# Eight early gate/up units with first products parked in DRAM, and a reordered Winograd schedule for the down projection

A Trainium2 kernel in Tile, reviewed for correctness before it was run.

## The reference

~~~python
import jax, jax.numpy as jnp
from jax import lax
import numpy as np
D_MODEL = 1024
BATCH = 1
SEQ = 1024
DEPTH = 1
GRID_W = 64
Q_BLOCK = 128
ROPE_THETA = 10000.0
EPS = 1e-6
MLA_HEADS = 8
MLA_NOPE_DIM = 64
MLA_ROPE_DIM = 32
MLA_V_DIM = 64
Q_LORA_RANK = 256
KV_LORA_RANK = 128
GQA_HEADS = 8
GQA_KV_HEADS = 2
GQA_HEAD_DIM = 64
IN_COLS = (Q_LORA_RANK, KV_LORA_RANK, MLA_ROPE_DIM,
           GQA_HEADS * GQA_HEAD_DIM, GQA_KV_HEADS * GQA_HEAD_DIM, GQA_KV_HEADS * GQA_HEAD_DIM)
D_IN = sum(IN_COLS)
MLA_OUT = MLA_HEADS * MLA_V_DIM
GQA_OUT = GQA_HEADS * GQA_HEAD_DIM
D_MIX = MLA_OUT + GQA_OUT
D_FF = 2816
N_MOD = 9
kernel_name = "hybrid_mla_gqa_macaron_adaln_encoder"
def rms_norm(x, g):
    xf = x.astype(jnp.float32)
    y = xf * lax.rsqrt(jnp.mean(xf * xf, axis=-1, keepdims=True) + EPS)
    return (y * g.astype(jnp.float32)).astype(x.dtype)
def modulate(h, shift, scale):
    return h * (1 + scale[:, None, :]) + shift[:, None, :]
def swiglu(h, w_gu, w_down):
    a, b = jnp.split(h @ w_gu, 2, axis=-1)
    return (jax.nn.silu(a) * b) @ w_down
def axial_angles(seq_len, dim):
    rows = seq_len // GRID_W
    row = jnp.repeat(jnp.arange(rows), GRID_W).astype(jnp.float32)
    col = jnp.tile(jnp.arange(GRID_W), rows).astype(jnp.float32)
    axis_dim = dim // 2
    inv_freq = ROPE_THETA ** (-(jnp.arange(axis_dim // 2, dtype=jnp.float32) * 2.0 / axis_dim))
    return row[:, None] * inv_freq[None, :], col[:, None] * inv_freq[None, :]
def rotate(x, ang):
    xf = x.astype(jnp.float32)
    x1, x2 = jnp.split(xf, 2, axis=-1)
    cos = jnp.cos(ang)[None, :, None, :]
    sin = jnp.sin(ang)[None, :, None, :]
    return jnp.concatenate([x1 * cos - x2 * sin, x1 * sin + x2 * cos], axis=-1).astype(x.dtype)
def axial_rope(x):
    seq_len, dim = x.shape[1], x.shape[-1]
    ang_row, ang_col = axial_angles(seq_len, dim)
    half = dim // 2
    return jnp.concatenate([rotate(x[..., :half], ang_row), rotate(x[..., half:], ang_col)], axis=-1)
def blocked_attention(q, k, v, scale):
    B, S, Hk, G, dk = q.shape
    nb = S // Q_BLOCK
    qb = q.reshape(B, nb, Q_BLOCK, Hk, G, dk).transpose(1, 0, 2, 3, 4, 5)
    def one_block(qi):
        s = jnp.einsum('bqhgd,bshd->bhgqs', qi, k).astype(jnp.float32) * scale
        p = jax.nn.softmax(s, axis=-1).astype(v.dtype)
        return jnp.einsum('bhgqs,bshe->bqhge', p, v)
    o = lax.map(one_block, qb)
    return o.transpose(1, 0, 2, 3, 4, 5).reshape(B, S, Hk * G * v.shape[-1])
def mla_group(q_lat, kv_lat, k_rope, g_q_lat, w_uq, g_kv_lat, w_ukv):
    B, S, _ = q_lat.shape
    q = (rms_norm(q_lat, g_q_lat) @ w_uq).reshape(B, S, MLA_HEADS, MLA_NOPE_DIM + MLA_ROPE_DIM)
    q_nope, q_pe = q[..., :MLA_NOPE_DIM], q[..., MLA_NOPE_DIM:]
    kv = (rms_norm(kv_lat, g_kv_lat) @ w_ukv).reshape(B, S, MLA_HEADS, MLA_NOPE_DIM + MLA_V_DIM)
    k_nope, v = kv[..., :MLA_NOPE_DIM], kv[..., MLA_NOPE_DIM:]
    q_pe = axial_rope(q_pe)
    k_pe = axial_rope(k_rope.reshape(B, S, 1, MLA_ROPE_DIM))
    q_full = jnp.concatenate([q_nope, q_pe], axis=-1)[:, :, :, None, :]
    k_full = jnp.concatenate([k_nope, jnp.broadcast_to(k_pe, (B, S, MLA_HEADS, MLA_ROPE_DIM))], axis=-1)
    return blocked_attention(q_full, k_full, v, (MLA_NOPE_DIM + MLA_ROPE_DIM) ** -0.5)
def gqa_group(q_in, k_in, v_in, g_qhead, g_khead):
    B, S, _ = q_in.shape
    q = axial_rope(rms_norm(q_in.reshape(B, S, GQA_HEADS, GQA_HEAD_DIM), g_qhead))
    k = axial_rope(rms_norm(k_in.reshape(B, S, GQA_KV_HEADS, GQA_HEAD_DIM), g_khead))
    v = v_in.reshape(B, S, GQA_KV_HEADS, GQA_HEAD_DIM)
    q = q.reshape(B, S, GQA_KV_HEADS, GQA_HEADS // GQA_KV_HEADS, GQA_HEAD_DIM)
    return blocked_attention(q, k, v, GQA_HEAD_DIM ** -0.5)
def setup_inputs(seed: int = 0) -> dict:
    key = jax.random.key(seed)
    ks = jax.random.split(key, 24)
    D, L = D_MODEL, DEPTH
    def w(k, shape, fan_in, mult=1.0):
        return jax.random.normal(k, shape, jnp.float32) * (fan_in ** -0.5) * mult
    def gain(k, shape):
        return 1.0 + 0.02 * jax.random.normal(k, shape, jnp.float32)
    return {
        "x": jax.random.normal(ks[0], (BATCH, SEQ, D), jnp.float32),
        "c": jax.random.normal(ks[1], (BATCH, D), jnp.float32),
        "w_ada": w(ks[2], (L, D, N_MOD * D), D, 0.5),
        "b_ada": 0.02 * jax.random.normal(ks[3], (L, N_MOD * D), jnp.float32),
        "g_ffn1": gain(ks[4], (L, D)),
        "w1_gu": w(ks[5], (L, D, 2 * D_FF), D),
        "w1_down": w(ks[6], (L, D_FF, D), D_FF),
        "g_mix": gain(ks[7], (L, D)),
        "w_in": w(ks[8], (L, D, D_IN), D),
        "g_q_lat": gain(ks[9], (L, Q_LORA_RANK)),
        "w_uq": w(ks[10], (L, Q_LORA_RANK, MLA_HEADS * (MLA_NOPE_DIM + MLA_ROPE_DIM)), Q_LORA_RANK),
        "g_kv_lat": gain(ks[11], (L, KV_LORA_RANK)),
        "w_ukv": w(ks[12], (L, KV_LORA_RANK, MLA_HEADS * (MLA_NOPE_DIM + MLA_V_DIM)), KV_LORA_RANK),
        "g_qhead": gain(ks[13], (L, GQA_HEAD_DIM)),
        "g_khead": gain(ks[14], (L, GQA_HEAD_DIM)),
        "g_out_mla": gain(ks[15], (L, MLA_OUT)),
        "g_out_gqa": gain(ks[16], (L, GQA_OUT)),
        "w_out": w(ks[17], (L, D_MIX, D), D_MIX),
        "g_ffn2": gain(ks[18], (L, D)),
        "w2_gu": w(ks[19], (L, D, 2 * D_FF), D),
        "w2_down": w(ks[20], (L, D_FF, D), D_FF),
        "g_final": gain(ks[21], (D,)),
    }
def reference(x, c, w_ada, b_ada, g_ffn1, w1_gu, w1_down, g_mix, w_in, g_q_lat, w_uq,
              g_kv_lat, w_ukv, g_qhead, g_khead, g_out_mla, g_out_gqa, w_out,
              g_ffn2, w2_gu, w2_down, g_final):
    offs = [int(o) for o in np.cumsum(IN_COLS)[:-1]]
    c_act = jax.nn.silu(c)
    for l in range(DEPTH):
        mod = c_act @ w_ada[l] + b_ada[l]
        (sh_f1, sc_f1, gt_f1, sh_m, sc_m, gt_m, sh_f2, sc_f2, gt_f2) = jnp.split(mod, N_MOD, axis=-1)
        h = modulate(rms_norm(x, g_ffn1[l]), sh_f1, sc_f1)
        x = x + 0.5 * gt_f1[:, None, :] * swiglu(h, w1_gu[l], w1_down[l])
        h = modulate(rms_norm(x, g_mix[l]), sh_m, sc_m)
        z = h @ w_in[l]
        q_lat, kv_lat, k_rope, q_g, k_g, v_g = jnp.split(z, offs, axis=-1)
        o_mla = mla_group(q_lat, kv_lat, k_rope, g_q_lat[l], w_uq[l], g_kv_lat[l], w_ukv[l])
        o_gqa = gqa_group(q_g, k_g, v_g, g_qhead[l], g_khead[l])
        o = jnp.concatenate([rms_norm(o_mla, g_out_mla[l]), rms_norm(o_gqa, g_out_gqa[l])], axis=-1)
        x = x + gt_m[:, None, :] * (o @ w_out[l])
        h = modulate(rms_norm(x, g_ffn2[l]), sh_f2, sc_f2)
        x = x + 0.5 * gt_f2[:, None, :] * swiglu(h, w2_gu[l], w2_down[l])
    return rms_norm(x, g_final)
_drawn_inputs = setup_inputs
def setup_inputs(seed=0):
    import zlib
    import numpy as np
    out = dict(_drawn_inputs(seed))
    spreads = {}
    factors = {'g_ffn1': 8.0,
     'g_mix': 8.0,
     'g_q_lat': 8.0,
     'g_kv_lat': 8.0,
     'g_qhead': 8.0,
     'g_khead': 8.0,
     'g_out_mla': 64.0,
     'g_out_gqa': 64.0,
     'g_ffn2': 22.379,
     'g_final': 7.561}
    for name, (base, spread) in spreads.items():
        noise = np.random.default_rng([zlib.crc32(name.encode()), seed]).standard_normal(out[name].shape)
        drawn = base * np.exp(spread * noise) if base else spread * noise
        out[name] = __import__('jax').numpy.asarray(drawn.astype(out[name].dtype))
    for name, factor in factors.items():
        out[name] = (out[name] * factor).astype(out[name].dtype)
    return out
~~~

## The kernel before

This version passed the check below.

Parts that the change does not touch are left out, as marked.

~~~python
from contextlib import ExitStack
import numpy as np
import concourse.bass as bass
import concourse.tile as tile
from concourse import mybir
from concourse.masks import make_identity
from concourse._compat import with_exitstack
F32 = mybir.dt.float32
BF16 = mybir.dt.bfloat16
F32R = mybir.dt.float32r
AF = mybir.ActivationFunctionType
ALU = mybir.AluOpType
AX = mybir.AxisListType
PSUM = bass.MemoryType.PSUM
DRAM = bass.MemoryType.DRAM
P = 128
D = 1024
S = 1024
KT = D // P
NT = S // P
FF = 2816
NF = FF // P
H = 8
EPS = 1e-6
RING = 9
RAWB = 2
NE = 4
TAIL = 3
YQ, YQ2, YL = 0, 1, 0
QB = 1
BN = 1
FS = 2
MLA_SCALE = 96.0 ** -0.5
GQA_SCALE = 0.125
def f32(ap):
    return ap.bitcast(F32)
class Stream:
    def __init__(self, nc, rawp, ring):
        self.nc, self.ring = nc, ring
        self.raw_pools = {"raw": (lambda: rawp.tile([P, 2048], F32, tag="raw", name="raw"), RAWB)}
# ... lines 41 to 45 left out
        self.raws, self.units = {}, {}
    def add(self, src, steps, raw="raw"):
        for st in steps:
            if isinstance(st, tuple):
                self.where[st[0]] = len(self.specs)
        self.specs.append((src, steps, raw))
    def _dma_ahead(self):
        while self.n_dma < min(self.hold, len(self.specs)):
            srcs, _, kind = self.specs[self.n_dma]
            many = isinstance(srcs, list)
            raws = []
            need = sum(1 for s in srcs if not isinstance(s, tuple)) if many else 1
            alloc, bufs = self.raw_pools[kind]
            if self.raw_live.get(kind, 0) + need > bufs:
                return
            for src in srcs if many else [srcs]:
                if isinstance(src, tuple):
                    self.nc.sync.dma_start(src[0](), src[1])
# ... lines 64 to 71 left out
                self.nc.sync.dma_start(dst, src)
                raws.append(raw[:, 0:n])
            self.raws[self.n_dma] = raws if many else raws[0]
            self.raw_live[kind] = self.raw_live.get(kind, 0) + need
            self.n_dma += 1
    def split(self, key, ap):
        nc, n = self.nc, ap.shape[1]
        hi = self.ring.tile([P, 512], F32R, tag="uh", name="uh")
        lo = self.ring.tile([P, 512], F32R, tag="ul", name="ul")
# ... lines 81 to 101 left out
    def _next_is_block(self):
        return isinstance(self.specs[self.i][1][self.j], tuple)
    def pump(self, n=2):
        while n and self.i < min(self.hold_step, len(self.specs)):
            if self._next_is_block() and self.live >= RING:
# ... lines 107 to 128 left out
class Background:
    def __init__(self):
        self.gens = []
    def spawn(self, gen):
        self.gens.append(gen)
        return gen
    def step(self):
        for g in list(self.gens):
            if next(g, self) is self:
                self.gens.remove(g)
    def finish(self, *which):
        while any(g in self.gens for g in which) if which else self.gens:
            self.step()
@with_exitstack
def encoder_layer(ctx: ExitStack, tc: tile.TileContext, a: dict, out: bass.AP):
    nc = tc.nc
    const = ctx.enter_context(tc.tile_pool(name="const", bufs=1))
    ring = ctx.enter_context(tc.tile_pool(name="ring", bufs=RING))
    rawp = ctx.enter_context(tc.tile_pool(name="rawp", bufs=RAWB, side="right"))
    tmp = ctx.enter_context(tc.tile_pool(name="tmp", bufs=6, side="right"))
    sm = ctx.enter_context(tc.tile_pool(name="sm", bufs=4, side="right"))
    sp = ctx.enter_context(tc.tile_pool(name="sp", bufs=4, side="right"))
    dram = ctx.enter_context(tc.tile_pool(name="dram", bufs=1, space=DRAM))
    st = Stream(nc, rawp, ring)
    st.raw_pools["graw"] = (lambda: t2("graw"), 2)
    bg = Background()
    def tick(n=2):
        bg.step()
        st.pump(n)
        ada_ticks[0] += 1
        if ada_ticks[0] % 2 == 0:
            ada.pump(1)
    t4pool = {}
    def t4(name, dt=F32):
        pool, bufs = t4pool["p"]
        return pool.tile([P, 1024], dt, tag="t4", name=name, bufs=bufs)
    def t2(name, dt=F32):
        return tmp.tile([P, 512], dt, tag="t2", name=name, bufs=6)
    def small(n, name):
        return sm.tile([P, 16], F32, tag="small", name=name, bufs=18)[:, 0:n]
    def mm3(o, ah, al, bh, bl, start, stop):
        nc.tensor.matmul(o, ah, bh, start=start, stop=False)
        nc.tensor.matmul(o, ah, bl, start=False, stop=False)
        nc.tensor.matmul(o, al, bh, start=False, stop=stop)
    def inv_rms(ss, dims, r):
        v = small(ss.shape[1], "v")
        if isinstance(dims, int):
            nc.vector.tensor_scalar(v, ss, 1.0 / dims, EPS, op0=ALU.mult, op1=ALU.add)
        else:
            for i, d in enumerate(dims):
                nc.vector.tensor_scalar(v[:, i:i + 1], ss[:, i:i + 1], 1.0 / d, EPS, op0=ALU.mult, op1=ALU.add)
        nc.gpsimd.tensor_tensor(r, v, neghalf[:, 0:ss.shape[1]], op=ALU.pow)
    NROW = 35
    ident = const.tile([P, P], F32, name="ident")
    make_identity(nc, ident)
    ones = const.tile([P, P], F32, name="ones")
    nc.vector.memset(ones, 1.0)
    neghalf = const.tile([P, 16], F32, name="neghalf")
    nc.vector.memset(neghalf, -0.5)
    cols = const.tile([P, NROW], F32, name="cols")
    C_GF1, C_GM, C_GF2, C_GQ, C_GKV = 8, 16, 24, 32, 34
    cact = const.tile([P, KT], F32, name="cact")
    xd = dram.tile([S, D], F32, name="xd")
    xd2 = dram.tile([S, D], F32, name="xd2")
    g_d = {nm: dram.tile([P, NF // 2, 512], F32, name=f"g_{nm}") for nm in ("A11", "A12", "A22", "S1", "S2", "S3", "S4")}
    ge_d = dram.tile([NE // 2, P, 512], F32, name="ge_d")
    gd = dram.tile([3, D], F32, name="gd")
    qn_d = dram.tile([2, 4, P, S], F32, name="qn_d")
    qp_d = dram.tile([2, 2, P, S], F32, name="qp_d")
    kn_d = dram.tile([2, 4, P, S], F32, name="kn_d")
    kp_d = dram.tile([2, 32, S], F32, name="kp_d")
    qg_d = dram.tile([2, 4, P, S], F32, name="qg_d")
    kg_d = dram.tile([2, P, S], F32, name="kg_d")
    v_d = dram.tile([H, P, NT, P], F32, name="v_d")
    vg_d = dram.tile([2, P, NT, P], F32, name="vg_d")
    modA = [const.tile([P, KT], F32, name=f"modA{i}") for i in range(3)]
    modB = [const.tile([P, KT], F32, name=f"modB{i}") for i in range(3)]
    p0p = ctx.enter_context(tc.tile_pool(name="p0", bufs=3, space=PSUM))
    p2p = ctx.enter_context(tc.tile_pool(name="p2", bufs=2, space=PSUM))
    p1p = ctx.enter_context(tc.tile_pool(name="p1", bufs=1, space=PSUM))
    BUT_ONE = ("0", "0", "0", "2", "2")
    SIX = ("0", "0", "0", "1", "2 low", "2 low")
    ALL_BANKS, PAIRS, SINGLES = ("0", "0", "0", "1", "2", "2"), ("2", "2"), ("0",)
# ... lines 212 to 214 left out
    def ps2():
        return p2p.tile([P, 1024], F32, tag="ps2", name="ps2")
    def ps1():
        if banks["pair"] is not None:
            p = banks["pair"][:, 512:1024]
            banks["pair"] = None
# ... lines 221 to 228 left out
        return (p0p if kind == "0" else p1p).tile([P, 512], F32, tag="ps1", name="ps1")
# ... lines 230 to 234 left out
    def ada_use(blk, kt):
        def use(raw):
            if kt == 0:
                if accs:
                    bg.finish()
                accs[blk] = t4("acc")
                nc.gpsimd.memset(accs[blk], 0.0)
                nc.sync.dma_start(accs[blk][0:1, :], a["b_ada"][blk:blk + 1, :])
            acc = accs[blk]
            nc.vector.scalar_tensor_tensor(out=acc, in0=raw, scalar=cact[:, kt:kt + 1], in1=acc,
                                           op0=ALU.mult, op1=ALU.add)
# ... lines 246 to 276 left out
    def sumsq(xt, ss):
        junk = tmp.tile([P, D], BF16, tag="t2", name="junk", bufs=6)[:, 0:xt.shape[1]]
        nc.scalar.activation(junk, xt, AF.Square, accum_out=ss)
    def norm_gen(t, xt, i, hTh=None, hTl=None, hf=None):
        ss = small(1, "ss")
        sumsq(xt, ss)
# ... lines 283 to 305 left out
    def alloc_hT(pool):
        hTh = [pool.tile([P, KT, 512], F32R, tag=f"hTh{c}", name=f"hTh{c}") for c in range(2)]
        hTl = [pool.tile([P, KT, 512], F32R, tag=f"hTl{c}", name=f"hTl{c}") for c in range(2)]
        return hTh, hTl
    def gated_add(x, p, gate):
        y = t2("gy")[:, 0:x.shape[1]]
        nc.vector.tensor_tensor(y, p, gate, op=ALU.mult)
        nc.vector.tensor_tensor(x, x, y, op=ALU.add)
    def bcast_row(pool, src, name):
        r = pool.tile([P, src.shape[0]], F32, name=name, bufs=1)
        nc.sync.dma_start(r, src.partition_broadcast(P))
        return r
    NU = NF
    def first_spec(i, fp):
        src = a[f"w{i}_gu"][fp, :, :, 0:1024].rearrange("e p c -> p e c")
        return src, [((i, 2 * fp + e, nm), slice(e * 1024 + o, e * 1024 + o + 512), None)
                     for nm, o in (("A11", 0), ("A12", 512)) for e in range(2)]
    def unit_specs(i, u, early):
        src = a[f"w{i}_gu"][u // 2, u % 2]
        A = [slice(j * 512, (j + 1) * 512) for j in range(4)]
        tmps = {}
        def comb(nm, eng, x, y, op):
            def f(raw):
                tmps[nm] = sp.tile([P, 512], F32, tag="S", name="S")
# ... lines 330 to 347 left out
    class GateUp:
# ... lines 349 to 351 left out
        def alloc(self, pool, names):
            for k2 in range(2):
                for nm in names:
                    h = pool.tile([P, 2, 512], F32R, name=f"{nm}h{k2}")
                    l = pool.tile([P, 2, 512], F32R, name=f"{nm}l{k2}")
                    for e in range(2):
                        self.Bh[nm, 2 * k2 + e] = h[:, e, :]
                        self.Bl[nm, 2 * k2 + e] = l[:, e, :]
        def split_b(self, nm, kk, src, eng):
            nc.scalar.copy(self.Bh[nm, kk], src)
            eng.tensor_tensor(self.Bl[nm, kk], src, f32(self.Bh[nm, kk]), op=ALU.subtract)
        def build(self, hf, kk, part):
            b11, b21, b12, b22 = hf[0][:, kk, :], hf[0][:, kk + 4, :], hf[1][:, kk, :], hf[1][:, kk + 4, :]
            if part == 0:
# ... lines 366 to 369 left out
            else:
                nc.gpsimd.tensor_tensor(b12, b22, b12, op=ALU.subtract)
                self.split_b("T3", kk, b12, nc.vector)
                self.split_b("B22", kk, b22, nc.gpsimd)
                nc.vector.tensor_tensor(b21, b21, b11, op=ALU.subtract)
                self.split_b("T4", kk, b21, nc.gpsimd)
        def prod(self, p, u, wn, bn, kks, start, stop):
            wh, wl = st.get((self.i, u, wn))
            for kk in kks:
                ks = slice(kk * P, (kk + 1) * P)
                f, l = start and kk == 0, stop and kk == 3
                bh, bl = self.Bh[bn, kk], self.Bl[bn, kk]
                nc.tensor.matmul(p, wh[:, ks], bh, start=f, stop=False, skip_group_check=True)
                nc.tensor.matmul(p, wh[:, ks], bl, start=False, stop=False, skip_group_check=True)
                nc.tensor.matmul(p, wl[:, ks], bh, start=False, stop=l, skip_group_check=True)
            if kks[-1] == 3:
                st.release((self.i, u, wn))
        def keep_p1(self, u):
            self.c1[u] = t2("c1")
            nc.scalar.copy(self.c1[u], self.bank[u])
        def post(self, u, i, c, p, add=None):
            fp, ab = divmod(u, 2)
            if ab == 0:
                s = self.s[fp, i, c] = gtp["s"]()
                if add is not None:
                    nc.vector.tensor_tensor(s, p, add, op=ALU.add)
                nc.scalar.activation(s, p if add is None else s, AF.Silu)
            else:
                s = self.s.pop((fp, i, c))
                g = gtp["g"]()
                if add is not None:
                    nc.vector.tensor_tensor(g, p, add, op=ALU.add)
                nc.vector.tensor_tensor(g, p if add is None else g, s, op=ALU.mult)
                self.g[G_NAME[i, c]] = g
                self.g_out(fp, G_NAME[i, c])
        def g_out(self, fp, nm):
            g = self.g
            def put(nm):
                (nc.sync if nm[0] == "A" else nc.gpsimd).dma_start(g_d[nm][:, fp, :], g[nm])
            def comb(nm, x, y, op, into=None):
                g[nm] = gtp["g"]() if into is None else g[into]
                nc.gpsimd.tensor_tensor(g[nm], g[x], g[y], op=op)
                put(nm)
            if nm != "A21":
                put(nm)
            if nm == "A11":
                comb("S3", "A11", "A21", ALU.subtract)
            if nm == "A22":
                comb("S1", "A21", "A22", ALU.add, "A21")
                comb("S2", "S1", "A11", ALU.subtract, "A11")
                comb("S4", "A12", "S2", ALU.subtract, "A12")
        def early(self, prepare):
            for u in range(NE):
                self.bank[u] = ps1()
            for q in range(5):
                prepare(q)
                for u0, qq in ((0, q), (2, q - 1)):
                    if not 0 <= qq < 4:
                        continue
                    for u in (u0, u0 + 1):
                        nm = ("A11", "B11") if qq < 2 else ("A12", "B21")
                        k0 = 2 * (qq % 2)
                        self.prod(self.bank[u], u, *nm, (k0, k0 + 1), qq < 2, True)
                        if qq == 1:
                            self.keep_p1(u)
                    bg.step()
                    st.pump(1)
            for u in range(NE):
                self.post(u, 0, 0, self.bank[u])
                self.bank[u] = None
                if u % 2:
                    nc.sync.dma_start(ge_d[u // 2], self.g["A21"])
        def early2(self, prepare):
            K4 = (0, 1, 2, 3)
            for u in range(NE):
                self.bank[u] = ps1()
                self.prod(self.bank[u], u, "A11", "B11", K4, True, True)
                self.keep_p1(u)
                st.pump(2)
                if u == QB:
                    builds = prepare()
                if u >= QB:
                    for k in range(BN):
                        next(builds, None)
                bg.step()
            for u in range(NE):
                self.prod(self.bank[u], u, "A12", "B21", K4, False, True)
                self.post(u, 0, 0, self.bank[u])
                self.bank[u] = None
                if u % 2:
                    nc.sync.dma_start(ge_d[u // 2], self.g["A21"])
                st.pump(2)
                for k in range(BN):
                    next(builds, None)
            for _ in builds:
                pass
        def run(self):
            use_banks(SIX)
            K4 = (0, 1, 2, 3)
            for u in range(NU):
                early = u < NE
                if early and u % 2:
                    self.g["A21"] = gtp["g"]()
                    nc.sync.dma_start(self.g["A21"], ge_d[u // 2])
                if not early:
                    self.bank[u] = ps1()
                    self.prod(self.bank[u], u, "A11", "B11", K4, True, True)
                    self.keep_p1(u)
                    tick()
                c1 = self.c1.pop(u)
                b = ps1()
                self.prod(b, u, "S2", "T2", K4, True, True)
                u2 = t2("U2")
                nc.vector.tensor_tensor(u2, b, c1, op=ALU.add)
                tick()
                if not early:
                    self.prod(self.bank[u], u, "A12", "B21", K4, False, True)
                    self.post(u, 0, 0, self.bank[u])
                    tick()
                self.prod(b, u, "S1", "T1", K4, False, True)
                u4 = t2("U4")
                nc.vector.tensor_tensor(u4, b, c1, op=ALU.add)
                tick()
                c = ps1()
                self.prod(c, u, "S3", "T3", K4, True, True)
                self.post(u, 1, 1, c, u4)
                tick()
                self.prod(b, u, "S4", "B22", K4, False, True)
                self.post(u, 0, 1, b, c1)
                tick()
                self.prod(c, u, "A22", "T4", K4, False, True)
                self.post(u, 1, 0, c, u2)
                del self.bank[u]
                tick()
    def gu_specs(i):
        for u in range(NU):
            for src, steps in unit_specs(i, u, "rest" if u < NE else None):
                st.add(src, steps)
    KP = NF // 2
    CH = ((0, 4), (4, 8), (8, KP))
    DOWN = (("A11", "B11"), ("A12", "B21"), ("S2", "T2"), ("S3", "T3"), ("S1", "T1"), ("A22", "T4"), ("S4", "B22"))
    wq = {}
    def wq_at(q, k0, k1):
        t, o = (wq["lo", q], 0) if k0 < 8 else (wq["hi", q], 8)
        return t[:, (k0 - o) * 512:(k1 - o) * 512]
    def down_specs(i):
        for j, (an, bn) in enumerate(DOWN):
            for n, (k0, k1) in enumerate(CH):
                def quarter(q):
                    return (lambda q=q, k0=k0, k1=k1: wq_at(q, k0, k1)), a[f"w{i}_down"][q, :, k0 * 512:k1 * 512]
                srcs = [g_d[an][:, k0:k1, :]]
                if j == 1:
                    srcs.append(quarter(2))
                if j == 2:
                    srcs += [quarter(3), quarter(1)]
                steps = []
                for k in range(k0, k1):
                    sl = slice((k - k0) * 512, (k - k0 + 1) * 512)
                    def add(o, x, y, eng, op=ALU.subtract, k=k):
                        def f(raw):
                            at = lambda q: wq_at(q, k, k + 1)
                            if o is None:
                                wq["t"] = sp.tile([P, 512], F32, tag="S", name="S")
                            eng.tensor_tensor(wq["t"] if o is None else at(o), at(x), at(y), op=op)
                        return f
                    if bn == "T2":
                        steps += [add(1, 3, 1, nc.gpsimd), add(0, 1, 0, nc.vector, ALU.add)]
                    if bn == "T3":
                        steps.append(add(2, 2, 0, nc.gpsimd))
                    if bn == "T1":
                        steps.append(add(None, 3, 0, nc.vector))
                    steps.append(((i, an, k), None, lambda raw, sl=sl: raw[0][:, sl]))
                    if bn == "T1":
                        steps.append(((i, bn, k), None, lambda raw: wq["t"]))
                    else:
                        q = {"B11": 0, "T2": 0, "T3": 1, "B21": 2, "T4": 2, "B22": 3}[bn]
                        steps.append(((i, bn, k), None, lambda raw, q=q, k=k: wq_at(q, k, k + 1)))
                st.add(srcs, steps)
    def wq_start(i, lo, hi):
        for q in range(4):
            wq["lo", q] = lo(q // 2)
            wq["hi", q] = hi.tile([P, (KP - 8) * 512], F32, name=f"wq{q}")
        for k0, k1 in CH:
            nc.sync.dma_start(wq_at(0, k0, k1), a[f"w{i}_down"][0, :, k0 * 512:k1 * 512])
    def down(i, x, gate, finish, before=None):
        acc = {}
        def mms(s, tt, j, k, start, stop):
            an, bn = DOWN[j]
            gh, gl = st.get((i, an, k))
            wh, wl = st.get((i, bn, k))
            tsl = slice(tt * P, (tt + 1) * P)
            p = acc[s][tt]
            nc.tensor.matmul(p, gh[:, tsl], wh, start=start, stop=False, skip_group_check=True)
            nc.tensor.matmul(p, gh[:, tsl], wl, start=False, stop=False, skip_group_check=True)
            nc.tensor.matmul(p, gl[:, tsl], wh, start=False, stop=stop, skip_group_check=True)
        def drain(p, c, half, last):
            for tt in range(4):
                if tt:
                    yield
                t = 4 * c + tt
                ns = slice(half * 512, (half + 1) * 512)
                gated_add(x[t][:, ns], p[tt], gate[:, ns])
                if last:
                    finish(t)
        for j, (c, half) in enumerate(((1, 0), (1, 0), (0, 0), (0, 1), (0, 1), (0, 0), (1, 1))):
            s = j % 2
            if j == 0:
                use_banks(ALL_BANKS)
                acc[0] = [ps1() for tt in range(4)]
                acc[1] = [ps1() for tt in range(4)]
            if j == 6:
                use_banks(PAIRS)
            start = j in (0, 1, 3)
            if before:
                before(j)
            nk = KP - (TAIL if j == 6 else 0)
            for k in range(nk):
                for tt in range(4):
                    mms(s, tt, j, k, start and k == 0, k == KP - 1)
                st.release((i, DOWN[j][0], k), (i, DOWN[j][1], k))
                tick(6)
            if j < 6:
                bg.spawn(drain(acc[s], c, half, j == 5))
        for tt in range(4):
            for k in range(nk, KP):
                mms(0, tt, 6, k, False, k == KP - 1)
            t = 4 + tt
            gated_add(x[t][:, 512:1024], acc[0][tt], gate[:, 512:1024])
            finish(t)
            if tt == 3:
                use_banks(ALL_BANKS)
                for k in range(nk, KP):
                    st.release((i, DOWN[6][0], k), (i, DOWN[6][1], k))
            tick(6)
    acc01 = {}
    def use01(q, kt):
        def use(raw):
            ac = acc01[q]
            nc.vector.scalar_tensor_tensor(out=ac, in0=raw[:, kt % 4 * 512:(kt % 4 + 1) * 512], scalar=cact[:, kt:kt + 1],
                                           in1=ac, op0=ALU.mult, op1=ALU.add)
        return use
    ends01 = []
    for q in range(4):
        for j in range(2):
            st.add(a["w_ada01"][q, j], [use01(q, 4 * j + e) for e in range(4)], raw="raw01")
        ends01.append(len(st.specs))
        if q < 2:
            st.add(*first_spec(1, q))
    hold_u0 = len(st.specs) + 1
    gu_specs(1)
    hold_d1 = len(st.specs)
    down_specs(1)
# ... lines 622 to 637 left out
    hold_f2 = len(st.specs)
    for fp in range(NE // 2):
        st.add(*first_spec(2, fp))
    hold_g2 = len(st.specs)
    gu_specs(2)
    hold_d2 = len(st.specs)
    down_specs(2)
    T_NAMES = ("B22", "T1", "T2", "T3", "T4")
    G_NAME = {(0, 0): "A21", (1, 0): "A22", (0, 1): "A11", (1, 1): "A12"}
    def gu_pools(es):
        gp = es.enter_context(tc.tile_pool(name="gp", bufs=1))
        gtp["s"] = lambda: gp.tile([P, 512], F32, tag="s", name="s", bufs=6)
        gtp["g"] = lambda: gp.tile([P, 512], F32, tag="g", name="g", bufs=6)
# ... lines 651 to 653 left out
    R1 = rs.enter_context(tc.tile_pool(name="R1", bufs=1, side="right"))
    ffn = GateUp(1)
    ffn.alloc(R1, ("B11", "B21"))
    ss_ = ExitStack()
    hs_ = ExitStack()
    hfp = hs_.enter_context(tc.tile_pool(name="hfp", bufs=2))
    hf = [hfp.tile([P, KT, 512], F32, tag="oh", name="hf") for c in range(2)]
    xs = ss_.enter_context(tc.tile_pool(name="xs", bufs=1, side="right"))
    st.raw_pools["raw01"] = (lambda: xs.tile([P, 2048], F32, tag="raw01", name="raw01", bufs=4), 4)
    t4pool["p"] = (xs, 2)
    x = [xs.tile([P, D], F32, name=f"x{t}") for t in range(NT)]
# ... lines 665 to 667 left out
    def start_gen(t):
# ... lines 669 to 674 left out
        xn = t4("xn")
        nc.vector.tensor_scalar(xn, x[t], r, None, op0=ALU.mult)
        yield
        c, q = divmod(t, 4)
        for half in range(2):
            p = ps1().rearrange("p (k q) -> p k q", k=4)
            for j in range(4):
                k = half * 4 + j
                nc.tensor.transpose(out=p[:, j, :], in_=xn[:, k * P:(k + 1) * P], identity=ident)
            nc.scalar.copy(hf[c][:, half * 4:half * 4 + 4, q * P:(q + 1) * P], p)
    rows = t2("rows")[0:NROW, 0:P]
    nc.scalar.dma_start(rows, a["rows"])
    x_loads(range(4))
    pc = ps1()
    nc.tensor.transpose(out=pc[:, 0:NROW], in_=rows, identity=ident[0:NROW, 0:NROW])
    nc.vector.tensor_copy(cols, pc[:, 0:NROW])
    nc.scalar.activation(cact, cols[:, 0:KT], AF.Silu)
    def acc_new(q):
        ac = xs.tile([P, 512], F32, tag="acc", name="acc", bufs=2)
        nc.gpsimd.memset(ac, 0.0)
        nc.scalar.dma_start(ac[0:1, :], a["b_ada01"][q:q + 1, :])
        acc01[q] = ac
    use_banks(BUT_ONE)
    modp = p1p.tile([P, 512], F32, tag="ps1", name="modp")
# ... lines 699 to 703 left out
    for t in range(4):
        bg.spawn(start_gen(t))
        bg.step()
    bg.finish()
    def modulate(c, k):
        nc.scalar.activation(hf[c][:, k, :], hf[c][:, k, :], AF.Identity,
                             scale=modA[0][:, k:k + 1], bias=modB[0][:, k:k + 1])
    def prepare1(q):
        if q == 4:
            for kk in range(4):
                ffn.build(hf, kk, 1)
            return
        if q == 1:
            for t in range(4, 8):
                bg.spawn(start_gen(t))
                bg.step()
        st.upto(ends01[q] + (1 if q < 2 else 0))
        p = modp[:, 4 * q:4 * q + 4]
        for m in range(4):
            nc.tensor.matmul(p[:, m:m + 1], acc01[q][:, m * P:(m + 1) * P], ones[:, 0:1], start=True, stop=True)
        if q < 2:
            acc_new(q + 2)
        ks = slice(2 * q, 2 * q + 2)
        nc.vector.tensor_copy(modB[0][:, ks], p[:, 0:2])
        nc.vector.scalar_tensor_tensor(out=modA[0][:, ks], in0=p[:, 2:4], scalar=1.0,
                                       in1=cols[:, C_GF1 + 2 * q:C_GF1 + 2 * q + 2], op0=ALU.add, op1=ALU.mult)
        for k in (2 * q, 2 * q + 1):
            modulate(0, k)
            ffn.split_b("B11" if k < 4 else "B21", k % 4, hf[0][:, k, :], nc.vector)
        if q == 3:
            bg.finish()
            ss_.close()
            R2.append(rs.enter_context(tc.tile_pool(name="R2", bufs=1, side="right")))
            ffn.alloc(R2[0], T_NAMES)
            st.hold, st.hold_step = hold_u0 + 1, hold_u0
            for kk in range(4):
                modulate(1, kk)
                modulate(1, kk + 4)
                ffn.build(hf, kk, 0)
    R2 = []
    gtp["s"], gtp["g"] = lambda: t2("es"), lambda: t2("eg")
    ffn.early(prepare1)
    hs_.close()
    gs = ExitStack()
    gup = gu_pools(gs)
    ada.raw_pools["raw"] = (lambda: gup.tile([P, D], F32, tag="ada", name="ada", bufs=2), 2)
    ada.hold = ada.hold_step = 10 ** 6
    st.hold, st.hold_step = hold_d1 + 2, hold_d1
    ffn.run()
    while ada.i < len(ada.specs):
        ada.pump(1)
    bg.finish()
    gs.close()
    rs.close()
    ds_ = ExitStack()
    dp = ds_.enter_context(tc.tile_pool(name="dp", bufs=1))
    t4pool["p"] = (dp, 4)
    def hT_pools(es, side):
        return [es[c].enter_context(tc.tile_pool(name=f"hT{c}", bufs=2, side=side)) for c in range(2)]
    def hT_tile(hp, dt=F32R):
        return hp.tile([P, KT * 512], dt, tag="hT", name="hT")
# ... lines 765 to 767 left out
    qp_ = qs_.enter_context(tc.tile_pool(name="wq", bufs=1, side="right"))
    wq_start(1, lambda c: hT_tile(hps[c], F32), qp_)
    x = [dp.tile([P, D], F32, name=f"x{t}") for t in range(NT)]
    st.hold = st.hold_step = hold_o
    st._dma_ahead()
    gate = bcast_row(dp, gd[0], "gate")
    def x_load(ts):
        for t in ts:
# ... lines 776 to 778 left out
    def hT_alloc():
        for l in (hTh, hTl):
            l.append(hT_tile(hps[len(l)]).rearrange("p (k q) -> p k q", k=KT))
    norms = {}
    def finish1(t):
        if t == 0 or t == 4:
            hT_alloc()
        nc.sync.dma_start(xd[t * P:(t + 1) * P, :], x[t])
        norms[t] = bg.spawn(norm_gen(t, x[t], 1, hTh, hTl))
    down(1, x, gate, finish1, lambda j: x_load(range(4)) if j == 1 else None)
    qs_.close()
    zs1 = ExitStack()
    zp1 = zs1.enter_context(tc.tile_pool(name="zp1", bufs=1, side="right"))
    VG = zp1.tile([P, 2, NT, P], F32R, name="VG")
    kgraw = zp1.tile([P, NT, P], F32, name="kgraw")
    def in_proj(t, nm, n, last=None):
        c, q = divmod(t, 4)
        qs = slice(q * P, (q + 1) * P)
# ... lines 797 to 816 left out
    latp = ls_.enter_context(tc.tile_pool(name="latp", bufs=1))
    lath = latp.tile([P, 3, S], F32R, name="lath")
    latl = latp.tile([P, 3, S], F32R, name="latl")
    zs = ExitStack()
    zp = zs.enter_context(tc.tile_pool(name="zp", bufs=1))
    t4pool["p"] = (zp, 4)
    kraw = latp.tile([P, NT, 32], F32, name="kraw")
    krr = latp.tile([P, NT, 32], F32, name="krr")
# ... lines 825 to 827 left out
    for nm, w in (("ct", 64), ("st", 64), ("cp", 32), ("sp", 32)):
        tb = (zp if w == 64 else latp).tile([P, NT, w], F32, name=f"tab_{nm}")
        nc.sync.dma_start(tb.rearrange("p t w -> p (t w)"), a[nm])
        tabs[nm] = tb
    gq = zp.tile([P, 64], F32, name="gq")
    gk = zp.tile([P, 64], F32, name="gk")
    nc.sync.dma_start(gq, a["g_qhead"].partition_broadcast(P))
    nc.sync.dma_start(gk, a["g_khead"].partition_broadcast(P))
    gql = latp.tile([P, 2], F32, name="gql")
# ... lines 837 to 849 left out
    ck = zp.tile([P, NT, 64], F32, name="ck")
    sk = zp.tile([P, NT, 64], F32, name="sk")
# ... lines 852 to 897 left out
    def split_store(p, n, dst, late=False):
        hi = sp.tile([P, 512], F32R, tag="S", name="sph")
        lo = sp.tile([P, 512], F32R, tag="S", name="spl")
        split2(hi[0:n], lo[0:n], p[0:n], late)
        nc.sync.dma_start(dst[0], f32(hi[0:n]))
        nc.sync.dma_start(dst[1], f32(lo[0:n]))
    def split2(hi, lo, p, late):
        if not late:
            nc.scalar.copy(hi, p)
# ... lines 907 to 947 left out
    def query_gen(t, p):
# ... lines 949 to 969 left out
        if t % 2 == 0:
            qg[0] = zp.tile([P, 4, 256], F32R, tag="qgh", name="qgh")
            qg[1] = zp.tile([P, 4, 256], F32R, tag="qgl", name="qgl")
# ... lines 973 to 993 left out
    def qpe_gen(t, p):
# ... lines 995 to 1001 left out
        if t % 4 == 0:
            qp_st[0] = rawp.tile([P, 2048], F32R, tag="raw", name="qp").rearrange("p (s j c) -> p s j c", s=2, j=2)
# ... lines 1004 to 1018 left out
    def v_proj(t):
# ... lines 1020 to 1023 left out
        vt = rawp.tile([P, 2048], F32R, tag="raw", name="vt")[:, 0:1024].rearrange("p (h e) -> p h e", h=H)
# ... lines 1025 to 1030 left out
    def kv_tile(tag, shape):
        n = kv_n[tag] = kv_n.get(tag, -1) + 1
        return kvp[n % 2].tile(shape, F32R, tag=tag, name=tag)
    def head_load(i):
        hd = Head()
        if i < 8:
            hd.gqa, hd.cb, h = True, 4 + i // 2, i
            j = h // 4
            if h % 4 == 0:
                K, V = kv_tile("K", [P, 2, S]), kv_tile("V", [P, NT, P])
# ... lines 1041 to 1047 left out
            if h % 2 == 0:
                Q = kv_tile("Q", [P, 2, S])
# ... lines 1050 to 1054 left out
            else:
                Q = heads[i - 1].Qp
# ... lines 1057 to 1071 left out
    def at_pool(name, bufs=1):
        return ats.enter_context(tc.tile_pool(name=name, bufs=bufs, side="right"))
# ... lines 1074 to 1122 left out
    def pv(g):
        gr = groups[g]
        po = p1p.tile([P, 512], F32, tag="ps1", name="po")
        for k in range(NT):
            V = heads[g // 4].V[:, k, :]
            nc.tensor.matmul(po[:, 0:256], V, gr.ph[:, k, :], start=(k == 0), stop=False)
            nc.tensor.matmul(po[:, 0:256], V, gr.pl[:, k, :], start=False, stop=(k == NT - 1))
        gr.ot = ap_.tile([P, 256], F32, tag="ot", name="ot")
        nc.scalar.copy(gr.ot, po[:, 0:256])
    def o_out(g):
        gr = groups.pop(g)
        hd = heads[g // 4]
        pr = p1p.tile([P, 512], F32, tag="ps1", name="pr")
        for e in range(2):
            nc.tensor.transpose(out=pr[:, e * P:(e + 1) * P], in_=gr.ot[:, e * P:(e + 1) * P], identity=ident)
        osum = ap_.tile([P, 2, 64], F32, tag="osum", name="osum")
# ... lines 1139 to 1151 left out
    LAG = 2
    NQ = 16 * NT
    pes = {}
    for s in range(NQ + LAG + 3):
# ... lines 1156 to 1161 left out
        if 0 <= b < NQ:
            g, e = divmod(b, 2)
            if e == 0:
                groups[g] = gr = Group()
                gr.ph = php[g % 2].tile([P, NT, 256], F32R, tag="ph", name="ph")
                gr.pl = php[g % 2].tile([P, NT, 256], F32R, tag="pl", name="pl")
# ... lines 1168 to 1179 left out
        if s < NQ:
            pe = ap_.tile([P, S], F32, tag="pe", name="pe", bufs=3)
# ... lines 1182 to 1205 left out
    t4w = wt.enter_context(tc.tile_pool(name="t4w", bufs=3, side="right"))
    t4pool["p"] = (t4w, 3)
    oA = ExitStack()
    oTpA = oA.enter_context(tc.tile_pool(name="oTpA", bufs=3))
    oTp = ws.enter_context(tc.tile_pool(name="oTp", bufs=5, side="right"))
    xwp = ws.enter_context(tc.tile_pool(name="xwp", bufs=6, side="right"))
    oT, x, hf = {}, {}, {}
    gate = bcast_row(t4w, gd[1], "gate")
    gout = t4w.tile([P, D], F32, name="gout", bufs=1)
    nc.sync.dma_start(gout, a["g_out"].partition_broadcast(P))
    gout = gout.rearrange("p (j w) -> p j w", j=8)
    def xw_load(t):
        x[t] = xwp.tile([P, D], F32, tag="xw", name="xw")
        nc.sync.dma_start(x[t], xd[t * P:(t + 1) * P, :])
    def o_gen(t):
# ... lines 1221 to 1237 left out
        oh = pool.tile([P, KT, P], F32R, tag="oth", name="oth")
        ol = pool.tile([P, KT, P], F32R, tag="otl", name="otl")
# ... lines 1240 to 1259 left out
    for c in range(2):
        for n in range(4):
            nsl = slice(n * 256, (n + 1) * 256)
            for tt in range(4):
# ... lines 1264 to 1286 left out
                if c == 1 and n == 0 and tt == 3:
# ... lines 1288 to 1290 left out
                    ffn.alloc(rs.enter_context(tc.tile_pool(name="R1b", bufs=1)), ("B11", "B21"))
# ... lines 1292 to 1295 left out
    def prepare2():
# ... lines 1297 to 1299 left out
        ffn.alloc(rs.enter_context(tc.tile_pool(name="R2b", bufs=1)), T_NAMES)
        def builds():
            for part in range(2):
                for kk in range(4):
# ... lines 1304 to 1318 left out
    wq_start(2, lambda c: hT_tile(hps2[c], F32), fs.enter_context(tc.tile_pool(name="wq3", bufs=1)))
    dp = fs.enter_context(tc.tile_pool(name="dp2", bufs=1))
    t4pool["p"] = (dp, 3)
    x = [dp.tile([P, D], F32, name=f"z{t}") for t in range(NT)]
# ... lines 1323 to 1329 left out
    gfin = dp.tile([P, D], F32, name="gfin")
# ... lines 1331 to 1371 left out
def _layout(inp):
# ... lines 1373 to 1401 left out
    for cn, sn, dim in (("ct", "st", 64), ("cp", "sp", 32)):
        rows = S // 64
        row = np.repeat(np.arange(rows), 64).astype(np.float32)
        col = np.tile(np.arange(64), rows).astype(np.float32)
# ... lines 1406 to 1418 left out
def kernel(**inputs):
# ... lines 1420 to 1423 left out
    for name, v in _layout(inputs).items():
        arrays[f"in_{name}_dram"] = v
        args[name] = nc.dram_tensor(f"in_{name}_dram", v.shape, mybir.dt.from_np(v.dtype), kind="ExternalInput").ap()
    out = nc.dram_tensor("out_0_dram", (S, D), F32, kind="ExternalOutput").ap()
# ... lines 1428 to 1432 left out
~~~

## The change

The change extends the early phase of both FFNs from four gate/up units to eight. Each early unit's first product goes to a DRAM buffer `p1_d` and is fetched one unit ahead in `run`, so it no longer occupies a `t2` slot for a long time. The construction of the T operands becomes a generator interleaved with the early products. The down projection's seven products are reordered so that U4 is drained once into two output blocks and each product needs only one operand sum, all on the Vector engine.

~~~diff
--- before.py
+++ after.py
@@ -23,9 +23,10 @@
 H = 8
 EPS = 1e-6
 RING = 9
 RAWB = 2
-NE = 4
+NQ0 = 4
+NE = 8
 TAIL = 3
 YQ, YQ2, YL = 0, 1, 0
 QB = 1
 BN = 1
@@ -191,8 +192,9 @@
     xd = dram.tile([S, D], F32, name="xd")
     xd2 = dram.tile([S, D], F32, name="xd2")
     g_d = {nm: dram.tile([P, NF // 2, 512], F32, name=f"g_{nm}") for nm in ("A11", "A12", "A22", "S1", "S2", "S3", "S4")}
     ge_d = dram.tile([NE // 2, P, 512], F32, name="ge_d")
+    p1_d = dram.tile([NE, P, 512], F32, name="p1_d")
     gd = dram.tile([3, D], F32, name="gd")
     qn_d = dram.tile([2, 4, P, S], F32, name="qn_d")
     qp_d = dram.tile([2, 2, P, S], F32, name="qp_d")
     kn_d = dram.tile([2, 4, P, S], F32, name="kn_d")
@@ -417,58 +419,82 @@
             if nm == "A22":
                 comb("S1", "A21", "A22", ALU.add, "A21")
                 comb("S2", "S1", "A11", ALU.subtract, "A11")
                 comb("S4", "A12", "S2", ALU.subtract, "A12")
+        def store_p1(self, u):
+            self.keep_p1(u)
+            nc.scalar.dma_start(p1_d[u], self.c1.pop(u))
+        def load_p1(self, u):
+            if u < NE:
+                self.c1[u] = t2("c1")
+                nc.sync.dma_start(self.c1[u], p1_d[u])
+        def early_out(self, u):
+            self.post(u, 0, 0, self.bank[u])
+            self.bank[u] = None
+            if u % 2:
+                nc.sync.dma_start(ge_d[u // 2], self.g["A21"])
+        def early_rest(self, builds):
+            K4 = (0, 1, 2, 3)
+            for u in range(NQ0, NE):
+                self.bank[u] = ps1()
+                self.prod(self.bank[u], u, "A11", "B11", K4, True, True)
+                self.store_p1(u)
+                next(builds, None)
+                st.pump(2)
+                bg.step()
+                self.prod(self.bank[u], u, "A12", "B21", K4, False, True)
+                self.early_out(u)
+                next(builds, None)
+                st.pump(2)
+                bg.step()
+            for _ in builds:
+                pass
         def early(self, prepare):
-            for u in range(NE):
+            for u in range(NQ0):
                 self.bank[u] = ps1()
             for q in range(5):
-                prepare(q)
+                if q < 4:
+                    builds = prepare(q)
                 for u0, qq in ((0, q), (2, q - 1)):
                     if not 0 <= qq < 4:
                         continue
                     for u in (u0, u0 + 1):
                         nm = ("A11", "B11") if qq < 2 else ("A12", "B21")
                         k0 = 2 * (qq % 2)
                         self.prod(self.bank[u], u, *nm, (k0, k0 + 1), qq < 2, True)
                         if qq == 1:
-                            self.keep_p1(u)
+                            self.store_p1(u)
+                        if qq == 3:
+                            self.early_out(u)
+                            next(builds, None)
                     bg.step()
                     st.pump(1)
-            for u in range(NE):
-                self.post(u, 0, 0, self.bank[u])
-                self.bank[u] = None
-                if u % 2:
-                    nc.sync.dma_start(ge_d[u // 2], self.g["A21"])
+            self.early_rest(builds)
         def early2(self, prepare):
             K4 = (0, 1, 2, 3)
-            for u in range(NE):
+            for u in range(NQ0):
                 self.bank[u] = ps1()
                 self.prod(self.bank[u], u, "A11", "B11", K4, True, True)
-                self.keep_p1(u)
+                self.store_p1(u)
                 st.pump(2)
                 if u == QB:
                     builds = prepare()
-                if u >= QB:
-                    for k in range(BN):
-                        next(builds, None)
+                if u > QB:
+                    next(builds, None)
                 bg.step()
-            for u in range(NE):
+            for u in range(NQ0):
                 self.prod(self.bank[u], u, "A12", "B21", K4, False, True)
-                self.post(u, 0, 0, self.bank[u])
-                self.bank[u] = None
-                if u % 2:
-                    nc.sync.dma_start(ge_d[u // 2], self.g["A21"])
+                self.early_out(u)
                 st.pump(2)
-                for k in range(BN):
-                    next(builds, None)
-            for _ in builds:
-                pass
+                next(builds, None)
+            self.early_rest(builds)
         def run(self):
             use_banks(SIX)
             K4 = (0, 1, 2, 3)
+            self.load_p1(0)
             for u in range(NU):
                 early = u < NE
+                self.load_p1(u + 1)
                 if early and u % 2:
                     self.g["A21"] = gtp["g"]()
                     nc.sync.dma_start(self.g["A21"], ge_d[u // 2])
                 if not early:
@@ -506,9 +532,12 @@
             for src, steps in unit_specs(i, u, "rest" if u < NE else None):
                 st.add(src, steps)
     KP = NF // 2
     CH = ((0, 4), (4, 8), (8, KP))
-    DOWN = (("A11", "B11"), ("A12", "B21"), ("S2", "T2"), ("S3", "T3"), ("S1", "T1"), ("A22", "T4"), ("S4", "B22"))
+    DOWN = (("A12", "B21"), ("A11", "B11"), ("S3", "T3"), ("S2", "T2"), ("A22", "T4"), ("S1", "T1"), ("S4", "B22"))
+    OUT = ((((1, 0),), ((1, 0),), ((0, 1),), ((0, 0),), ((0, 0),), ((0, 1), (1, 1)), ((1, 1),)))
+    SUMS = {"T3": (1, 3, 1, ALU.subtract), "T2": (0, 1, 0, ALU.add), "T4": (2, 2, 0, ALU.subtract),
+            "T1": (None, 3, 0, ALU.subtract)}
     wq = {}
     def wq_at(q, k0, k1):
         t, o = (wq["lo", q], 0) if k0 < 8 else (wq["hi", q], 8)
         return t[:, (k0 - o) * 512:(k1 - o) * 512]
@@ -518,40 +547,36 @@
                 def quarter(q):
                     return (lambda q=q, k0=k0, k1=k1: wq_at(q, k0, k1)), a[f"w{i}_down"][q, :, k0 * 512:k1 * 512]
                 srcs = [g_d[an][:, k0:k1, :]]
                 if j == 1:
-                    srcs.append(quarter(2))
+                    srcs.append(quarter(0))
                 if j == 2:
                     srcs += [quarter(3), quarter(1)]
                 steps = []
                 for k in range(k0, k1):
                     sl = slice((k - k0) * 512, (k - k0 + 1) * 512)
-                    def add(o, x, y, eng, op=ALU.subtract, k=k):
+                    def add(o, x, y, op, k=k):
                         def f(raw):
                             at = lambda q: wq_at(q, k, k + 1)
                             if o is None:
                                 wq["t"] = sp.tile([P, 512], F32, tag="S", name="S")
-                            eng.tensor_tensor(wq["t"] if o is None else at(o), at(x), at(y), op=op)
+                            nc.vector.tensor_tensor(wq["t"] if o is None else at(o), at(x), at(y), op=op)
                         return f
-                    if bn == "T2":
-                        steps += [add(1, 3, 1, nc.gpsimd), add(0, 1, 0, nc.vector, ALU.add)]
-                    if bn == "T3":
-                        steps.append(add(2, 2, 0, nc.gpsimd))
-                    if bn == "T1":
-                        steps.append(add(None, 3, 0, nc.vector))
+                    if bn in SUMS:
+                        steps.append(add(*SUMS[bn]))
                     steps.append(((i, an, k), None, lambda raw, sl=sl: raw[0][:, sl]))
                     if bn == "T1":
                         steps.append(((i, bn, k), None, lambda raw: wq["t"]))
                     else:
                         q = {"B11": 0, "T2": 0, "T3": 1, "B21": 2, "T4": 2, "B22": 3}[bn]
                         steps.append(((i, bn, k), None, lambda raw, q=q, k=k: wq_at(q, k, k + 1)))
                 st.add(srcs, steps)
     def wq_start(i, lo, hi):
-        for q in range(4):
-            wq["lo", q] = lo(q // 2)
+        for q in (2, 1, 0, 3):
+            wq["lo", q] = lo(0 if q in (1, 2) else 1)
             wq["hi", q] = hi.tile([P, (KP - 8) * 512], F32, name=f"wq{q}")
         for k0, k1 in CH:
-            nc.sync.dma_start(wq_at(0, k0, k1), a[f"w{i}_down"][0, :, k0 * 512:k1 * 512])
+            nc.sync.dma_start(wq_at(2, k0, k1), a[f"w{i}_down"][2, :, k0 * 512:k1 * 512])
     def down(i, x, gate, finish, before=None):
         acc = {}
         def mms(s, tt, j, k, start, stop):
             an, bn = DOWN[j]
@@ -561,26 +586,29 @@
             p = acc[s][tt]
             nc.tensor.matmul(p, gh[:, tsl], wh, start=start, stop=False, skip_group_check=True)
             nc.tensor.matmul(p, gh[:, tsl], wl, start=False, stop=False, skip_group_check=True)
             nc.tensor.matmul(p, gl[:, tsl], wh, start=False, stop=stop, skip_group_check=True)
-        def drain(p, c, half, last):
+        def drain(p, outs, last):
             for tt in range(4):
                 if tt:
                     yield
-                t = 4 * c + tt
+                half = outs[0][1]
                 ns = slice(half * 512, (half + 1) * 512)
-                gated_add(x[t][:, ns], p[tt], gate[:, ns])
+                y = t2("gy")
+                nc.vector.tensor_tensor(y, p[tt], gate[:, ns], op=ALU.mult)
+                for c, _ in outs:
+                    nc.vector.tensor_tensor(x[4 * c + tt][:, ns], x[4 * c + tt][:, ns], y, op=ALU.add)
                 if last:
-                    finish(t)
-        for j, (c, half) in enumerate(((1, 0), (1, 0), (0, 0), (0, 1), (0, 1), (0, 0), (1, 1))):
+                    finish(tt)
+        for j, outs in enumerate(OUT):
             s = j % 2
             if j == 0:
                 use_banks(ALL_BANKS)
                 acc[0] = [ps1() for tt in range(4)]
                 acc[1] = [ps1() for tt in range(4)]
             if j == 6:
                 use_banks(PAIRS)
-            start = j in (0, 1, 3)
+            start = j in (0, 1, 2, 6)
             if before:
                 before(j)
             nk = KP - (TAIL if j == 6 else 0)
             for k in range(nk):
@@ -588,9 +616,9 @@
                     mms(s, tt, j, k, start and k == 0, k == KP - 1)
                 st.release((i, DOWN[j][0], k), (i, DOWN[j][1], k))
                 tick(6)
             if j < 6:
-                bg.spawn(drain(acc[s], c, half, j == 5))
+                bg.spawn(drain(acc[s], outs, j == 5))
         for tt in range(4):
             for k in range(nk, KP):
                 mms(0, tt, 6, k, False, k == KP - 1)
             t = 4 + tt
@@ -612,10 +640,12 @@
     for q in range(4):
         for j in range(2):
             st.add(a["w_ada01"][q, j], [use01(q, 4 * j + e) for e in range(4)], raw="raw01")
         ends01.append(len(st.specs))
-        if q < 2:
+        if q < NQ0 // 2:
             st.add(*first_spec(1, q))
+    for fp in range(NQ0 // 2, NE // 2):
+        st.add(*first_spec(1, fp))
     hold_u0 = len(st.specs) + 1
     gu_specs(1)
     hold_d1 = len(st.specs)
     down_specs(1)
@@ -708,12 +738,8 @@
     def modulate(c, k):
         nc.scalar.activation(hf[c][:, k, :], hf[c][:, k, :], AF.Identity,
                              scale=modA[0][:, k:k + 1], bias=modB[0][:, k:k + 1])
     def prepare1(q):
-        if q == 4:
-            for kk in range(4):
-                ffn.build(hf, kk, 1)
-            return
         if q == 1:
             for t in range(4, 8):
                 bg.spawn(start_gen(t))
                 bg.step()
@@ -735,12 +761,17 @@
             ss_.close()
             R2.append(rs.enter_context(tc.tile_pool(name="R2", bufs=1, side="right")))
             ffn.alloc(R2[0], T_NAMES)
             st.hold, st.hold_step = hold_u0 + 1, hold_u0
-            for kk in range(4):
-                modulate(1, kk)
-                modulate(1, kk + 4)
-                ffn.build(hf, kk, 0)
+            def builds():
+                for part in range(2):
+                    for kk in range(4):
+                        if part == 0:
+                            modulate(1, kk)
+                            modulate(1, kk + 4)
+                        ffn.build(hf, kk, part)
+                        yield
+            return builds()
     R2 = []
     gtp["s"], gtp["g"] = lambda: t2("es"), lambda: t2("eg")
     ffn.early(prepare1)
     hs_.close()
~~~

## The check

The check is the build for the chip, then a run in the instruction-level simulator with its race detector on. The run must end, and the outputs must be finite and agree with the reference within bounds. The ways it can end:

A. it passes
B. a data race: two accesses to the same memory (SBUF, PSUM or DRAM) that nothing orders, a PSUM bank conflict among them
C. a semaphore race: a wait that different increments can meet, or an increment or clear that is not ordered with a wait and can change what the wait sees
D. deadlock or hang: instructions wait on each other for ever, whether the build finds the cycle, the simulator stops, or the run times out
E. NaN or inf turns up in an output or on the way
F. wrong values: finite, but they differ from the reference by more than the check allows
G. a read of memory that was never written or still holds another tile's data, or an access out of bounds
H. the build refuses the kernel: no space, an operand or instruction that the hardware rules do not allow, or a check of the builder such as low-precision accumulation
I. the chip stops the program with an error

## The review, before the run

**Down algebra (the largest rewrite).** Slots are `s = j % 2`, with starts at j in (0, 1, 2, 6).
- acc[0] holds P2, then P7 (start), P7+P4, and P3 (start).
- acc[1] holds P1 (start), then P1+P6 = U2, then U4 = U2+P5.
- `OUT` gives (1,0): P2+P1 = C11. It gives (0,1): P7+U4 = C22. It gives (0,0): U2+(P7+P4) = C21. It gives (1,1): U4+P3 = C12.
- All four are right. T4 is built as B21−T2, so the plus sign on P4 is right.
- The extra parentheses around `OUT` are only grouping, and it has seven entries.

**Operand sums, in place in `wq`.**
- j2: q1 = q3−q1 = T3. j3: q0 = q1+q0 = T2. j4: q2 = q2−q0 = T4. j5: t = q3−q0 = B12−B11 = T1.
- Each original that is a product operand is split before it is overwritten: B21 at j0 before j4, and B11 at j1 before j3.
- Loads match: q2 comes from `wq_start`, q0 with j1, and q3 and q1 with j2.
- `hold_d1 + 2` lets only two j0 specs go ahead of `wq_start`, and those carry no quarter. They read `g_d["A12"]` for fp 0–7. Those writes are issued by u = 15, while the 9-unit ring delays the reads until the last units.

**`wq` slots shared with hT.**
- `lo(0 if q in (1, 2) else 1)` puts q2 and q1 in the first pool, and q0 and q3 in the second, two slots each.
- `finish(0)` runs after j5 and takes the first pool. q1 was last used at j3 and q2 at j4.
- `finish(4)` comes after all k < 8 splits of j6, so q0 and q3 are free.

**Accumulators and drains.**
- A drain needs four steps, and j+1 supplies 11 ticks (8 in j6). It is therefore emitted before j+2 reuses or restarts the bank.
- With `ALL_BANKS`, acc[0] takes the four singles and acc[1] the two pairs.
- `use_banks(PAIRS)` in j6 still hands out only acc[1]'s banks, as before.
- The j5 drain updates `x[4+tt]` half 1 before the tail's `gated_add`. x[0..3] is first used by the j2 drain, after the load at j == 1.

**Early phase.**
- `builds` is bound at q = 3, and its first use is qq == 3, also at q = 3. q = 4 no longer calls `prepare`.
- The generator has 8 yields. Consumption is 4 + 8 in `early`, or 2 + 4 + 8 in `early2`, and `for _ in builds` closes it before `hs_.close()`.
- hf[0] is overwritten only after all B11/B21 splits. hf[1] kk and kk+4 are modulated once, before their part 0 build.

**Ring of 9.**
- Units 0–3 need at most 8 live entries.
- In `early_rest`, `get` of A12 for u needs at most one later A11 in between.
- `hold_u0` now sits after the extra `first_spec` entries, so `hold_step` admits units 4–7.

**P1 through DRAM.**
- `store_p1` runs when kk 2 and 3 of A11·B11 are done (qq == 1), or after the full K4, so the bank holds complete P1.
- All eight [P,512] blocks are written before `run`. `load_p1` covers u = 0..7, and u ≥ 8 uses `keep_p1`.
- The write goes through the Activation queue and the read through Sync. `p1_d` is a tile in the DRAM pool, so the dependency is tracked like that of `g_d`, which also crosses queues. The same holds for FFN2 overwriting what FFN1 read.
- `t2` in `run`: two c1, one U2 and one U4 take 4 of the 6 slots, and the short-lived `gtmp` of FFN1's run comes on top. The old start held four c1 plus U2 and U4, which is 6.

**Other counts.**
- `ge_d` has 4 rows for u//2 = 0..3. `NE` is even, so gate/up pairs stay whole.
- `early_out` sets `bank[u] = None`, so `del self.bank[u]` in `run` works.
- `early_rest` takes PSUM banks only after units 0–3 are posted.
- SBUF gains no new tile.

**Least trusted place.** This is the unseen hold setting around `early2`. The range between `hold_f2` and `hold_g2` grew from 2 specs to 4. A literal offset there would make `st.get` fail for some of units 4–7. Because `hold_g2` is a named mark, that is unlikely.

Chances: A 86%, B 2%, C 1%, D 4%, E 1%, F 3%, G 1%, H 2%, I 0%.
Forecast: A.

## The result

The version passed the check. It also gave the right result on a Trainium2 chip.

## Why

The result says only that this version passed the check and gave the right result on a chip. No ablation was run, so the reasons below come from reading the printed code.

**Product order in `down`.** The new order holds because four lists agree: `DOWN`, `OUT`, `SUMS` and `start = j in (0, 1, 2, 6)`.
- Slot 0 holds A12·B21, then a fresh S3·T3, then that plus A22·T4, then a fresh S4·B22.
- Slot 1 holds A11·B11, then adds S2·T2, then S1·T1.
- Summing by `OUT`, each of the four output blocks gets its Winograd terms once. The last slot 1 value serves both (0,1) and (1,1).
- Keeping the old set `(0, 1, 3)` would have added S3·T3 onto A12·B21 and restarted slot 1 at j = 3, giving finite wrong values (not run).

**In-place operand sums.** `SUMS` overwrites q1 at j = 2, q0 at j = 3 and q2 at j = 4.
- B11 is split at j = 1 and B21 at j = 0, so both are taken before they are lost. B12 itself is never a product operand.
- At j = 5 the code forms q3 − q0 with q0 already T2. That is B22 − (B22 − B12 + B11) = B12 − B11, which is T1.
- The sign of T4 (`2, 2, 0, ALU.subtract`) is B21 − T2, so its product is added. Reversed operands would have flipped one term (not run).

**Reuse of accumulator banks.** `drain` needs four background steps. Each following product gives 11 ticks, and j = 6 gives 8 before its tail. Every drain is therefore emitted before its slot is written again at j + 2, and Tile orders the matmul behind the read. Slot 1 is read and then accumulated further. The Trainium skill's page "PSUM — Partial Sum Buffer" allows a synchronised read in the middle of a group.

**Completion of x.** For each `tt`, the j = 5 drain adds to both output blocks and only then calls `finish(tt)`. The other half of `x[0..3]` was drained after j = 3 and j = 4. The tail reaches `finish(4 + tt)` after that drain, because 8 ticks cover 4 steps.

**`wq` slots shared with hT.** `lo(0 if q in (1, 2) else 1)` puts q2 and q1 in the pool that `finish(0)` takes. Both are dead by j = 5.

**P1 through DRAM.** `store_p1` copies a complete A11·B11, either after k = 2, 3 or after the full `K4`. `p1_d` is a pool tile, so the Scalar-queue write and the Sync-queue read are tracked.
- `load_p1(u + 1)` keeps two c1 tiles live. With U2 and U4 that makes 4 of the 6 `t2` slots.
- Keeping all eight c1 tiles in the `t2` tag would have needed more than its 6 slots and could not have been scheduled (not run).

**Early phase.** In `early`, `builds` becomes the generator at q = 3, where it is first advanced; before that it is None and unused. Its 8 yields are covered by 12 calls in `early` and 14 in `early2`. The closing loop drains it before `hs_.close()`. Units 0 to 3 need at most 8 live blocks. In each `first_spec` at most one A11 lies between a unit's A11 and its A12, so units 4 to 7 also fit the ring of 9.

**Not settled.** Part of the body of `unit_specs`, the hold settings around `early2` and part of `ps1` are left out. Their agreement with `NE = 8` is shown only by the two right results.

## On a chip

`p1_d` is written from the Scalar queue and read from the Sync queue, and the Trainium skill's page "DMA: Bandwidth & Descriptors" says only the full completion count orders two such DMAs. Here the chip also gave the right result, which agrees with the wait being present; one right run does not show that every timing would hold.

## The review in hindsight

The forecast was A, and it was right. The deciding step was the slot-by-slot sum: "It gives (0,1): P7+U4 = C22. It gives (0,0): U2+(P7+P4) = C21. It gives (1,1): U4+P3 = C12." Together with the operand line "j4: q2 = q2−q0 = T4", it closed the place where a wrong value was most likely. The `t2` count, 4 of 6 against 6 of 6 before, closed one possible deadlock.

One step is thin rather than wrong: "the 9-unit ring delays the reads until the last units". It holds if a unit there means a split block, since the ring does not hold 9 gate/up units, and the limit of two `raw` buffers (`RAWB = 2`) also delays these reads. The conclusion stands if each gate/up unit is one spec, which the printed lines do not show.

The named least trusted place, the hold setting around `early2`, lies in lines left out. The review marked it as unseen and kept the doubt small.

## What to carry to other kernels

When a schedule of accumulated products is reordered, write out what each PSUM slot holds after every step, and check the start set, the drain targets and the operand sums against that list, signs included. For operands updated in place, note the last use of each original and of each intermediate before it is overwritten. When more results must stay alive across phases, count the slots at the peak: parking them in a tracked DRAM tile and fetching one unit ahead can bring the count back down.
